# A change to a kernel

A Trainium2 kernel in raw Bass. Each change is traced through the code before it is run; then its result is given, and at the end why.

## The inputs

From the reference program:

~~~python
D_MODEL = 1024
BATCH = 1
SEQ = 512
DEPTH = 1
CHUNK = 64
A_HEADS = D_MODEL // 128
A_HEAD_DIM = 64
A_LEFT_CHUNKS = 8
A_BAND = A_LEFT_CHUNKS + 1
A_MAX_REL = 128
B_HEADS = D_MODEL // 128
B_Q_LORA = D_MODEL // 4
B_KV_LORA = D_MODEL // 8
B_NOPE = 64
B_ROPE = 32
B_V_DIM = 64
B_QK_DIM = B_NOPE + B_ROPE
ROPE_THETA = 10000.0
Q_BLOCK = 128
A_WIDTH = A_HEADS * A_HEAD_DIM
B_WIDTH = B_HEADS * B_V_DIM
D_MIX = A_WIDTH + B_WIDTH
IN_COLS = 3 * A_WIDTH + B_Q_LORA + B_KV_LORA + B_ROPE
D_FF = ((8 * D_MODEL // 3 + 127) // 128) * 128
EPS = 1e-6
NEG_INF = -1e30
CONV_WIDTH = D_MODEL // 2
RWKV_WIDTH = D_MODEL - CONV_WIDTH
RWKV_HEAD = 64
RWKV_HEADS = RWKV_WIDTH // RWKV_HEAD
CONV_K = 31
DECAY_LORA = 64
A_LORA = 64
GATE_LORA = 160
D_FF_2 = 2816
FFN_CONV_K = 3
N_RWKV_IN = 3 * RWKV_WIDTH + DECAY_LORA + A_LORA + GATE_LORA
N_IN = 2 * CONV_WIDTH + N_RWKV_IN
RMS_EPS = 1e-6
LN_EPS = 1e-5
LNX_EPS = 64e-5
_drawn_inputs = setup_inputs
def setup_inputs(seed=0):
    out = dict(first_inputs(seed))
    for name, value in second_inputs(seed + 1).items():
        if name != "x":
            out[name + "_2"] = value
    return out
def setup_inputs(seed=0):
    import zlib
    import numpy as np
    out = dict(_drawn_inputs(seed))
    spreads = {}
    factors = {'mix_norm': 4.59,
     'a_q_norm': 8.0,
     'a_k_norm': 8.0,
     'b_q_lat_norm': 8.0,
     'b_kv_lat_norm': 7.97,
     'b_q_nope_norm': 8.0,
     'b_q_rope_norm': 8.0,
     'b_k_nope_norm': 8.0,
     'b_k_rope_norm': 8.0,
     'ffn2_norm': 2.696,
     'mix_pre_g_2': 2.737,
     'mix_post_g_2': 3.769,
     'conv_dw_b_2': 7.093,
     'conv_ln_g_2': 15.96,
     'conv_ln_b_2': 37.096,
     'w2_2': 5.873,
     'k_k_2': 39.82,
     'k_a_2': 3.992,
     'lnx_g_2': 18.68,
     'lnx_b_2': 50.85,
     'ffn_pre_g_2': 2.869,
     'ffn_post_g_2': 4.144,
     'ffn_dw_b_2': 7.506}
    for name, (base, spread) in spreads.items():
        noise = np.random.default_rng([zlib.crc32(name.encode()), seed]).standard_normal(out[name].shape)
        drawn = base * np.exp(spread * noise) if base else spread * noise
        out[name] = __import__('jax').numpy.asarray(drawn.astype(out[name].dtype))
    for name, factor in factors.items():
        out[name] = (out[name] * factor).astype(out[name].dtype)
    return out
~~~

## The kernel

This version passes the check below. Parts that the changes do not touch are left out, as marked.

~~~python
from contextlib import ExitStack
import numpy as np
import concourse.bass as bass
from concourse import mybir
P = 128
T = 512
NT = T // P
D = 1024
KD = D // P
DFF = 2816
KF = DFF // P
CH = 64
# ... lines 13 to 27 left out
def starts(items):
    at, n = {}, 0
    for name, count in items:
        at[name] = n
        n += count
    return at, n
SLAB_AT, N_SLABS = starts(SLABS)
# ... lines 35 to 71 left out
def constants():
# ... lines 73 to 90 left out
    tables = [np.ascontiguousarray(np.concatenate([np.asarray(c[k]).astype(np.float32) for k, _ in cols], 1))
              for cols in (BOTH_COLS, BLOCK1_COLS, BLOCK2_COLS)]
# ... lines 93 to 96 left out
    rope = np.stack([np.cos(ang).T[j], np.sin(ang).T[j] * sign], 1).astype(np.float32)
    return (*tables, np.ascontiguousarray(rope))
def build(nc, x_in, slabs, ada_in, vec_in, both_in, block1_in, block2_in, rope_in, relb_in, lora_in, g2b_in,
          y_out):
    ctx = ExitStack()
    with ctx:
        base = -(-nc.sbuf_base // 64) * 64
        cursor = [base]
        def place(name, cols, dt=F32, offset=None):
            if offset is None:
                offset = cursor[0]
                cursor[0] += -(-4 * cols // 32) * 32
            return nc.alloc_sbuf_tensor_at(name, [P, cols], dt, offset=offset)
# ... lines 110 to 115 left out
        tmp_t = place("tmp", 6 * T)
        vec_t, both_t = place("vec", N_VEC), place("both", N_BOTH)
# ... lines 118 to 120 left out
        mod_t, small_t = place("mod", 48 + 32), place("small", 256)
# ... lines 122 to 127 left out
        tmp = tiles(tmp_t, 6)
        act_hi, act_lo = tiles(acth_t, KF), tiles(actl_t, KF)
        def slot(name, at, n, dt=F32, w=T):
            assert at * T + n * w <= 2 * KF * T, name
            return tiles(place(name, n * w, dt, offset=arena + 4 * T * at), n, w)
        qa, ka, qn, kn = slot("qa", 0, 4), slot("ka", 4, 4), slot("qn", 8, 4), slot("kn", 12, 4)
        qr, kr, va = slot("qr", 16, 2), slot("kr", 18, 1), slot("va", 19, 4)
        cq, ckv = slot("cq", 23, 2), slot("ckv", 25, 1)
        cq_hi, cq_lo = slot("cq_hi", 26, 2, F32R), slot("cq_lo", 28, 2, F32R)
        ckv_hi, ckv_lo = slot("ckv_hi", 30, 1, F32R), slot("ckv_lo", 31, 1, F32R)
        rope, vb, relb = slot("rope", 32, 2), slot("vb", 34, 4), slot("relb", 38, 2)
        adaw = slot("adaw", 40, 2, w=SLAB)
        probT = slot("probT", 23, 8)
        prob = slot("prob", 31, 3)
        arena_t = place("in_arena", 2 * KF * T, offset=arena)
        in_arena = tiles(arena_t, 2 * KF)
        in_h = tiles(place("in_h", 2 * KD * T, offset=h_at), 2 * KD)
# ... lines 145 to 151 left out
        g2b, lora_act2 = g2b_t, tmp[:, 5, :]
# ... lines 153 to 155 left out
        mid_a = slot("mid_a", 0, KD)
        mid_h = tiles(place("mid_h", KD * T, offset=h_at), KD)
        bank_pair = [ctx.enter_context(nc.psum_tensor(f"banks{i}", [P, 2 * T], F32)) for i in range(4)]
        bank = [bank_pair[i // 2][:, T * (i % 2):T * (i % 2) + T] for i in range(8)]
        def vec(k, j=0, n=1):
            return vec_t[:, VEC_AT[k] + j:VEC_AT[k] + j + n]
        def const(k):
            for t, at, cols in ((both_t, BOTH_AT, BOTH_COLS), (block1_t, BLOCK1_AT, BLOCK1_COLS),
                                (block2_t, BLOCK2_AT, BLOCK2_COLS)):
                if k in at:
                    return t[:, at[k]:at[k] + dict(cols)[k]]
        ident = const("ident")
        mod = mod_t[:, 0:48]
        gs = {"mixpre": mod_t[:, 48:56], "ffnpre": mod_t[:, 56:64]}
        gp = {"mixpost": mod_t[:, 64:72], "ffnpost": mod_t[:, 72:80]}
        shf = {"mixpre": mod_t[:, 0:8], "ffnpre": mod_t[:, 24:32]}
# ... lines 172 to 177 stand in the diff
        def S(name):
            if name not in sems:
                sems[name] = ctx.enter_context(nc.semaphore(name))
            return sems[name]
# ... lines 182 to 185 left out
            return both[:, :, g, CH * c:CH * c + CH]
        def made_at(half, name, g):
            _, b, part, parts = RK_PLAN[half, name, g]
# ... lines 189 to 194 stand in the diff
            return t64.unsqueeze(1).to_broadcast([P, NC, CH])
        block = ctx.enter_context(nc.Block())
        @block.sync
        def _(sp):
            for h in range(2):
                sp.dma_start(xT[:, 4 * h:4 * h + 4, :], x_in[:, 4 * h:4 * h + 4, :]).then_inc(S(f"x_in{h}"), 16)
            for dst, src in ((both_t, both_in), (vec_t, vec_in), (block1_t, block1_in)):
                sp.dma_start(dst[:, :], src).then_inc(S("tables_in"), 16)
# ... lines 203 to 228 left out
        def _(pe):
            mm = nc.tensor.matmul
            def passes(out, hi, lo, rhs_hi, rhs_lo, start, stop):
                mm(out, hi, rhs_hi, start=start, stop=False, skip_group_check=True)
                mm(out, hi, rhs_lo, start=False, stop=False, skip_group_check=True)
                return mm(out, lo, rhs_hi, start=False, stop=stop, skip_group_check=True)
# ... lines 235 to 254 left out
            def spread(out, cols, heads):
                w = P // heads
                for t in range(NT):
                    for e in range(heads):
                        c = cols[:, heads * t + e:heads * t + e + 1].to_broadcast([P, w])
                        if heads == 1:
                            last = nc.tensor.transpose(out[:, P * t:P * t + P], c, ident)
                        else:
                            last = mm(out[w * e:w * e + w, P * t:P * t + P], c, ident, start=True, stop=True,
                                      skip_group_check=True)
                return last
            def norm_stats(name):
                q = NORMS.index(name)
                pe.wait_ge(S("norm_acc"), 6 * q + 6)
                stat(bank[7], tmp[:, 4, :], const("ones"), True, 1).then_inc(S("norm_stat"), 1)
                pe.wait_ge(S("norm_square"), 8 * q + 8)
                stat(bank[7], tmp[:, 1, :], const("ones"), False, 1).then_inc(S("norm_stat"), 1)
            def norm_spread(name):
                q = NORMS.index(name)
                pe.wait_ge(S("norm_rs"), q + 1)
                spread(bank[6], n_rs, 1).then_inc(S("norm_spread"), 1)
# ... lines 276 to 278 left out
            def gate_up(name, o, norm):
                at = SLAB_AT[name]
                def pair(i, u, wait_k=None):
                    pe.wait_ge(S("ff_product"), i * 2 + (o + u + 1))
                    for m in range(2):
                        n = 2 * u + m
                        product(bank[n], i * 4 + (at + n), (at + n) % RING, h_hi, h_lo,
# ... lines 286 to 291 left out
            def down(name, o, done, done_at, norm):
                at = SLAB_AT[name]
                for m in range(KD):
                    if m >= 4:
                        pe.wait_ge(S(done), done_at + m - 3)
                    elif name == "down3":
# ... lines 298 to 300 left out
                    for s, (k0, k1) in enumerate(DOWN_CUT):
                        n = at + 3 * m + s
# ... lines 303 to 313 left out
            def head_stat(name, bk, col, mask, width, start):
                pe.wait_ge(S("hd_square"), raw_n[0] + 1)
                stat(bank[bk][:, col:col + NT * width], tmp[:, raw_n[0] % 2, :], const(mask)[:, 0:width], start, width)\
                    .then_inc(S("hd_stat"), 1)
                raw_n[0] += 1
# ... lines 319 to 326 stand in the diff
                         ("kr0", 7, 8, "quarter", 1, False)] + \
                        [(IN1_RAW[4 + j], 5, 8 * j, "head2", 2, j == 0) for j in range(8)]
            pe.wait_ge(S("norm_std"), 2)
            for m in range(16):
                if m < 12:
                    if m >= 4:
                        pe.wait_ge(S("in1_raw"), m - 3)
                    product(bank[m % 4], at + m, (at + m) % RING, h_hi, h_lo, wait_k=after_norm("mix") if m == 0 else None)\
                        .then_inc(S("slab_done"), 1)
                else:
                    pe.wait_ge(S("w_split"), at + m + 1)
                    for k in (2 * (m - 12), 2 * (m - 12) + 1):
                        for t in range(NT):
# ... lines 340 to 345 stand in the diff
                if m == 6:
                    pe.wait_ge(S("hd_rs"), 1)
                    head_spread(hd_rs["lat"][:, 0:4], 1)
                    head_spread(hd_rs["lat"][:, 4:8], 1)
                if m == 7:
                    head_spread(hd_rs["lat"][:, 8:12], 1)
            for t in range(14):
# ... lines 353 to 365 left out
                pe.wait_ge(S("in1_raw"), 16 + t - 3)
                for k in ks:
                    w = slice(P * (first + k), P * (first + k) + P)
                    if t < 10:
                        last = passes(bank[t % 4], w_hi[:, r, w], w_lo[:, r, w], a_hi[:, k, :], a_lo[:, k, :],
                                      k == 0, k == len(ks) - 1)
# ... lines 372 to 377 stand in the diff
                        spec = (i * 8, "head2", 2)
                    elif i < 6:
                        spec = (32 + 16 * (i - 4), "head4", 4)
# ... lines 381 to 406 stand in the diff
                qs = slice(P * q, P * q + P)
                if h < 8:
                    mm(out[:, 0:L], qa[e64, j, qs], ka[e64, j, 0:L], start=True, stop=True).then_inc(S("scores"), 1)
                    return
                e32 = slice(32 * (h % 4), 32 * (h % 4) + 32)
                mm(out[:, 0:L], qn[e64, j, qs], kn[e64, j, 0:L], start=True, stop=False, skip_group_check=True)
                mm(out[:, 0:L], qr[e32, (h - 8) // 4, qs], kr[e32, 0, 0:L], start=False, stop=False,
                   skip_group_check=True, tile_position=(32 * (h % 4), 0))
                e1 = slice(32 * (h % 4), 32 * (h % 4) + 1)
                mm(out[:, L - CH:L], const("maskq")[e1, :], const("maskk")[e1, :], start=False, stop=True,
                   skip_group_check=True, tile_position=(32 * (h % 4), 0)).then_inc(S("scores"), 1)
            def turn(s):
# ... lines 419 to 421 left out
                for kt in range(s % NT + 1):
                    last = nc.tensor.transpose(bank[3 + s % 2][:, P * kt:P * kt + P], prob[:, s % 3, P * kt:P * kt + P], ident)
                last.then_inc(S("turned"), 1)
            def values(h):
                pe.wait_ge(S("probT"), NT * h + NT)
                if h % 2 == 0 and h >= 4:
                    pe.wait_ge(S("o_lo"), h // 2 - 1)
                v = va if h < 8 else vb
                for kt in range(NT):
                    last = mm(bank[5 + (h // 2) % 2][CH * (h % 2):CH * (h % 2) + CH, P * kt:T],
                              v[:, kt, CH * (h % 8):CH * (h % 8) + CH], probT[:, NT * (h % 2) + kt, P * kt:T],
                              start=kt == 0, stop=kt == NT - 1, skip_group_check=True)
                last.then_inc(S("values"), 1)
            for s in range(16 * NT + 2):
                if s < 16 * NT:
# ... lines 437 to 442 stand in the diff
            def short(name, done, done_at, wait_k, norm):
                at = SLAB_AT[name]
                for m in range(KD):
                    if m >= 4:
                        pe.wait_ge(S(done), done_at + m - 3)
                    product(bank[m % 4], at + m, (at + m) % RING, h_hi, h_lo, wait_k=wait_k if m == 0 else None)\
# ... lines 449 to 451 left out
            pe.wait_ge(S("probT"), 16 * NT)
# ... lines 453 to 457 left out
            at = SLAB_AT["in2"]
            def project(m):
                if m >= 4:
                    pe.wait_ge(S("in2_raw"), m - 3 if m <= 18 else 16 + (m - 19) // 2)
                product(bank[m % 4], at + m, (at + m) % RING, h_hi, h_lo, wait_k=after_norm("mixpre") if m == 0 else None)\
# ... lines 463 to 472 left out
            def made_in(pairs, name, g, half):
                b, _ = free_banks(name, g, half)
                for i, (lhs, rhs) in enumerate(pairs):
                    for c in range(NC):
                        for e in range(2):
                            r = const("eye64")[CH * e:CH * e + CH, :] if rhs is None else chunk(rhs, e, g, c)
                            last = mm(bank[b][CH * e:CH * e + CH, CH * c:CH * c + CH], chunk(lhs, e, g, c), r,
# ... lines 480 to 491 left out
            def lora_products(half):
                for n in range(6 * half, 6 * half + 6):
# ... lines 494 to 501 left out
                    if i < 2:
                        r = slice(CH * i, CH * i + CH)
                        mm(out[:, :], lora[r, 0, fs], lora_act[r, 0, :], start=True, stop=True).then_inc(S("lora_mm"), 1)
                    else:
                        mm(out[:, :], lora[:, 1, fs], lora_act[:, 1, :], start=True, stop=False)
                        mm(out[:, :], g2b[0:32, fs], lora_act2[0:32, :], start=False, stop=True).then_inc(S("lora_mm"), 1)
            def key_norms(half):
                for g in range(2):
# ... lines 510 to 512 left out
                    mm(bank[6 + g][:, :], const("block"), tmp[:, g, :], start=True, stop=True).then_inc(S("rk_kst"), 1)
            def bonus_sum(half, g):
                pe.wait_ge(S("rk_bz"), 2 * half + g + 1)
                pe.wait_ge(S("lora_out"), 6 * half + 6)
                mm(bank[4 + g][:, :], const("block"), mR[:, g, :], start=True, stop=True).then_inc(S("rk_bsum"), 1)
            def recurrence(half):
# ... lines 519 to 602 left out
                for g in range(2):
                    pe.wait_ge(S("rk_dsq"), 2 * half + g + 1)
                    mm(bank[6 + g][:, :], const("block"), tmp[:, g, :], start=True, stop=True).then_inc(S("rk_dst"), 1)
# ... lines 606 to 618 left out
            def made_plain(name, lhs, rhs, g, half):
                b, _ = free_banks(name, g, half)
                out = bank[b]
                mm(out[:, :], lhs, rhs[:, g, :], start=True, stop=True).then_inc(S("rk_mm"), 1)
# ... lines 623 to 627 left out
            def conv_stats():
                for j in range(4):
                    pe.wait_ge(S("conv_square"), j + 1)
                    stat(bank[7], tmp[:, j, :], const("ones"), j == 0, 1).then_inc(S("conv_stat"), 1)
            def conv_spread():
                pe.wait_ge(S("conv_rs"), 1)
                pe.wait_ge(S("conv_d"), 4)
                spread(bank[6], n_rs, 1).then_inc(S("conv_spread"), 1)
# ... lines 636 to 657 left out
            at = SLAB_AT["up"]
            def up_pair(i, u, wait_k=None):
                for m in range(2):
                    n = 2 * u + m
                    pe.wait_ge(S("taps"), i * 4 + (n + 1))
                    product(bank[n], i * 4 + (at + n), (at + n) % RING, h_hi, h_lo,
# ... lines 664 to 671 left out
        def _(act):
            f = nc.scalar.activation
            def norm_squares(name, src, wait=None):
                q = NORMS.index(name)
                for j in range(KD):
# ... lines 677 to 680 left out
                    f(tmp[:, j % 2 if j else 4, :], src[:, j, :], ACT.Square).then_inc(S("norm_square"), 1)
                act.wait_ge(S("norm_stat"), 2 * q + 2)
                f(n_std, bank[7][:, 0:4], ACT.Sqrt, bias=EPS, scale=1.0 / D).then_inc(S("norm_std"), 1)
            def norm_hi(name):
                for j in range(KD):
                    act.wait_ge(S("norm_t"), 8 * SCALED_AT[name] + j + 1)
                    if name in shf:
                        f(h_hi[:, j, :], tmp[:, 4 + j % 2, :], ACT.Identity, bias=shf[name][:, j:j + 1]).then_inc(S("norm_hi"), 1)
                    else:
                        f(h_hi[:, j, :], tmp[:, 4 + j % 2, :], ACT.Copy).then_inc(S("norm_hi"), 1)
            def gate_up(name, o):
                at = SLAB_AT[name]
                with act.Fori(0, KF // 2) as i:
                    for u in range(2):
                        act.wait_ge(S("slab_done"), i * 4 + (at + 2 * u + 2))
                        act.wait_ge(S("ff_product"), i * 2 + (o + u + 1))
                        f(tmp[:, 2 + u, :], bank[2 * u][:, :], ACT.Silu).then_inc(S("silu"), 1)
            norm_squares("ffn1", xT, lambda j: act.wait_ge(S(f"x_in{j // 4}"), 16) if j % 4 == 0 else None)
            norm_hi("ffn1")
            gate_up("gu1", 0)
            norm_squares("mix", xT, lambda j: act.wait_ge(S("x_new"), j + 1))
            act.wait_ge(S("slab_done"), SLAB_AT["in1"])
            act.dma_start(rope, rope_in).then_inc(S("rope_in"), 16)
            for h in range(2):
                act.dma_start(relb[:, h, :], relb_in[h]).then_inc(S(f"relb_in{h}"), 16)
            act.dma_start(silc, ada_in[48]).then_inc(S("c_in"), 16)
            for a in range(2):
                act.dma_start(adaw[:, a, :], ada_in[a]).then_inc(S(f"ada_in{a}"), 16)
            norm_hi("mix")
            act.wait_ge(S("c_in"), 16)
            f(silc, silc, ACT.Silu).then_inc(S("silu_c"), 1)
            def next_modulation(a):
                if a + 2 < 48:
                    act.wait_ge(S("ada_sum"), a + 1)
                    act.dma_start(adaw[:, a % 2, :], ada_in[a + 2]).then_inc(S(f"ada_in{a % 2}"), 16)
            raw = {"cq0": cq[:, 0, :], "cq1": cq[:, 1, :], "ckv0": ckv[:, 0, :], "kr0": kr[:, 0, :]}
            for j in range(4):
                raw |= {f"qa{j}": qa[:, j, :], f"ka{j}": ka[:, j, :], f"qn{j}": qn[:, j, :], f"kn{j}": kn[:, j, :]}
            raw |= {"qr0": qr[:, 0, :], "qr1": qr[:, 1, :]}
            for i, name in enumerate(IN1_RAW + LATENT_RAW):
                act.wait_ge(S("in1_raw"), i + 1 if i < 12 else i + 5)
# ... lines 722 to 728 stand in the diff
                    f(hd_rs["lat"][:, 0:4], bank[7][:, 0:4], ACT.Sqrt, bias=EPS, scale=1.0 / 256).then_inc(S("hd_std"), 1)
                    f(hd_rs["lat"][:, 4:8], bank[7][:, 4:8], ACT.Sqrt, bias=EPS, scale=1.0 / 128).then_inc(S("hd_std"), 1)
                    f(hd_rs["lat"][:, 8:12], bank[7][:, 8:12], ACT.Sqrt, bias=EPS, scale=1.0 / 32).then_inc(S("hd_std"), 1)
# ... lines 732 to 737 stand in the diff
                    f(up[:, 0:32], bank[7][:, 0:32], ACT.Sqrt, bias=EPS, scale=1.0 / 64).then_inc(S("hd_std"), 1)
                    f(up[:, 32:64], bank[7][:, 32:64], ACT.Sqrt, bias=EPS, scale=1.0 / 32).then_inc(S("hd_std"), 1)
                    f(up[:, 64:96], bank[7][:, 64:96], ACT.Sqrt, bias=EPS, scale=1.0 / 64).then_inc(S("hd_std"), 1)
            def softmax(s):
                h, q = divmod(s, NT)
                L = P * (q + 1)
                act.wait_ge(S("row_nmax"), s + 1)
                if s >= 3:
# ... lines 746 to 751 left out
            def keep_turned(s):
                h, q = divmod(s, NT)
# ... lines 754 to 756 left out
                n = NT * (h % 2)
# ... lines 758 to 762 left out
            for s in range(16 * NT + 2):
                if s < 16 * NT:
                    softmax(s)
                if s >= 2:
                    keep_turned(s - 2)
                    h, q = divmod(s - 2, NT)
                    if q == 3 and h < 6:
                        act.wait_ge(S("row_nmax"), NT * (h + 1))
                        act.dma_start(relb[:, h % 2, :], relb_in[h + 2]).then_inc(S(f"relb_in{h % 2}"), 16)
                    if q % 2:
                        next_modulation(16 + 2 * h + q // 2)
# ... lines 774 to 795 left out
            def move(name, dst, g, half, scale=1.0):
                act.wait_ge(S("rk_mm"), RK_PLAN[half, name, g][0])
                f(rows(dst, g), made_at(half, name, g), ACT.Copy, scale=scale).then_inc(S("rk_" + name), 1)
# ... lines 799 to 804 left out
            def lora_outs(half):
                for g in range(2):
                    G = 2 * half + g
                    for i, (dst, bias) in enumerate(((rk_w, "w0"), (rk_a, "a0"), (rk_g, None))):
                        act.wait_ge(S("lora_mm"), 3 * G + i + 1)
                        src = bank[4 + (3 * G + i) % 2][:, :]
                        if bias:
                            f(dst[:, g, :], src, ACT.Sigmoid, bias=vec(bias, G)).then_inc(S("lora_out"), 1)
                        else:
                            if half:
                                act.wait_ge(S("rk_out"), 2)
                            f(dst[:, g, :], src, ACT.Copy).then_inc(S("lora_out"), 1)
            def key_squares(half):
                for g in range(2):
                    act.wait_ge(S("rk_kk"), 2 * half + g + 1)
                    f(tmp[:, g, :], mP[:, g, :], ACT.Square).then_inc(S("rk_ksq"), 1)
# ... lines 821 to 829 left out
            def recurrence(half):
# ... lines 831 to 854 left out
                if half:
                    for j in range(4):
                        act.wait_ge(S("conv_d"), j + 1)
                        f(tmp[:, j, :], conv_out[:, j, :], ACT.Square).then_inc(S("conv_square"), 1)
# ... lines 859 to 865 left out
                for g in range(2):
                    move("d", mQ, g, half)
                    act.wait_ge(S("rk_d"), 2 * half + g + 1)
                    f(tmp[:, g, :], mQ[:, g, :], ACT.Square).then_inc(S("rk_dsq"), 1)
# ... lines 870 to 895 left out
            for j in range(4):
                act.wait_ge(S("conv_t"), j + 1)
                f(conv_out[:, j, :], conv_out[:, j, :], ACT.Silu, bias=vec("conv_ln_b", j)).then_inc(S("conv_silu"), 1)
# ... lines 899 to 901 left out
            with act.Fori(0, KF // 2) as i:
                for u in range(2):
                    act.wait_ge(S("up_product"), i * 2 + (u + 1))
                    for m in range(2):
                        n = 2 * u + m
                        act.wait_ge(S("slab_done"), i * 4 + (SLAB_AT["up"] + n + 1))
                        w2 = vec_t[:, bass.ds(i * 12 + (VEC_AT["ffn_dw_w"] + 3 * n + 2), 1)]
                        b = vec_t[:, bass.ds(i * 4 + (VEC_AT["ffn_dw_b"] + n), 1)]
                        f(tmp[:, n, :], bank[n][:, :], ACT.Identity, bias=b, scale=w2).then_inc(S("tap2"), 1)
                    act.wait_ge(S("taps"), i * 4 + (4 + 2 * u + 1))
                    f(tmp[:, 2 * u, :], tmp[:, 2 * u, :], ACT.Silu).then_inc(S("up_silu"), 1)
            norm_squares("ffnpost", mid_h, lambda j: act.wait_ge(S("mid_h"), j + 1))
        @block.vector
        def _(dve):
            v = nc.vector
            step = [0]
            def link(ins):
                step[0] += 1
                ins.then_inc(S("vector_step"), 1)
                dve.wait_ge(S("vector_step"), step[0])
            def sum_squares(name, j):
# ... lines 923 to 928 left out
                v.tensor_tensor(tmp[:, 4, :], tmp[:, 4, :], tmp[:, j % 2, :], ALU.add).then_inc(S("norm_acc"), 1)
            def norm_rs(name):
                q = NORMS.index(name)
                dve.wait_ge(S("norm_std"), q + 1)
                v.reciprocal(n_rs, n_std).then_inc(S("norm_rs"), 1)
# ... lines 934 to 961 left out
            def hidden(i, u, o, product):
                t = tmp[:, 4 + u, :]
                at = i * 2 + u
                dve.wait_ge(S(product), i * 2 + ((o if product == "ff_product" else 0) + u + 3))
                hi = acth_t[:, bass.ds(at * T, T)]
                v.tensor_copy(hi, t).then_inc(S("act_hi"), 1)
                dve.wait_ge(S("act_hi"), i * 2 + (o + u + 1))
                v.tensor_tensor(actl_t[:, bass.ds(at * T, T)], t, hi, ALU.subtract).then_inc(S("act_lo"), 1)
            def gate_up(name, o):
                with dve.Fori(0, KF // 2) as i:
                    for u in range(2):
                        dve.wait_ge(S("silu"), i * 2 + (o + u + 1))
                        dve.wait_ge(S("act_lo"), i * 2 + (o + u + 1))
                        v.tensor_tensor(tmp[:, 4 + u, :], tmp[:, 2 + u, :], bank[2 * u + 1][:, :], ALU.mult)\
                            .then_inc(S("ff_product"), 1)
                        hidden(i, u, o, "ff_product")
            def add_half(o, at, n_slabs, scale, norm):
                for m in range(KD):
                    sum_squares(norm, m - 1)
                    dve.wait_ge(S("slab_done"), at + n_slabs * (m + 1))
                    v.scalar_tensor_tensor(out=xT[:, m, :], in0=bank[m % 4][:, :], scalar=scale, in1=xT[:, m, :],
                                           op0=ALU.mult, op1=ALU.add).then_inc(S("x_new"), 1)
            for name, n in (("ff_product", 2), ("act_lo", 2), ("taps", 4), ("up_product", 2)):
                for _ in range(n):
                    v.memset(small_t[:, 255:256], 0.0).then_inc(S(name), 1)
# ... lines 987 to 989 left out
            dve.wait_ge(S("tables_in"), 48)
            norm_split("ffn1", vec("ffn1_norm", 0, 8))
# ... lines 992 to 998 stand in the diff
                else:
                    dve.wait_ge(S("ada_sum"), a)
                v.tensor_tensor_reduce(out=mod_product, in0=adaw[:, a % 2, :], in1=silc, scale=1.0, scalar=0.0,
                                       op0=ALU.mult, op1=ALU.add, accum_out=mod[:, a:a + 1]).then_inc(S("ada_sum"), 1)
            applied = [0]
# ... lines 1004 to 1010 stand in the diff
            def split_latent(src, hi, lo):
                link(v.tensor_copy(hi, src))
# ... lines 1013 to 1025 stand in the diff
                    v.reciprocal(hd_rs["lat"], hd_rs["lat"]).then_inc(S("hd_rs"), 1)
                if m == 6:
                    dve.wait_ge(S("hd_spread"), 1)
                    link(v.scalar_tensor_tensor(out=cq[:, 0, :], in0=cq[:, 0, :], scalar=vec("b_q_lat_norm", 0),
                                                in1=bank[6][:, :], op0=ALU.mult, op1=ALU.mult))
                    apply(cq[:, 1, :], vec("b_q_lat_norm", 1)).then_inc(S("hd_applied"), 1)
                    dve.wait_ge(S("hd_applied"), 1)
                    for k in range(2):
                        split_latent(cq[:, k, :], cq_hi[:, k, :], cq_lo[:, k, :])
                    apply(ckv[:, 0, :], vec("b_kv_lat_norm")).then_inc(S("hd_applied"), 1)
                    dve.wait_ge(S("hd_applied"), 2)
# ... lines 1037 to 1045 stand in the diff
            for t in range(14):
                if t in (2, 5, 13):
                    dve.wait_ge(S("slab_done"), SLAB_AT["uq"] + (2, 5, 13).index(t) + 1)
                else:
# ... lines 1050 to 1077 stand in the diff
                dve.wait_ge(S("scores"), s + 1)
                if s >= 4:
                    dve.wait_ge(S("probs"), s - 3)
                if h < 8:
# ... lines 1082 to 1085 left out
                    link(v.tensor_tensor_reduce(out=prob[:, s % 3, 0:L], in0=bank[s % 3][:, 0:L],
                                                in1=relb[:, h % 2, T - L:T], scale=1.0, scalar=LOWEST,
                                                op0=ALU.add, op1=ALU.max, accum_out=row_max[:, c:c + 1]))
                    v.tensor_scalar(row_nmax[:, c:c + 1], row_max[:, c:c + 1], -1.0, None, ALU.mult).then_inc(S("row_nmax"), 1)
# ... lines 1090 to 1092 left out
            def normalise(s):
                L, c = P * (s % NT + 1), s % 4
                dve.wait_ge(S("probs"), s + 1)
                link(v.reciprocal(row_sum[:, c:c + 1], row_sum[:, c:c + 1]))
# ... lines 1097 to 1101 left out
            for s in range(16 * NT + 3):
                if s < 16 * NT:
                    score_max(s)
                if 1 <= s <= 16 * NT:
# ... lines 1106 to 1111 stand in the diff
                        out_lo(h // 2 - 1)
            out_lo(7)
            dve.wait_ge(S("ada_sum"), 48)
            link(v.tensor_tensor(mod, mod, vec("ada_b", 0, 48), ALU.add))
            v.scalar_tensor_tensor(out=gs["mixpre"], in0=mod[:, 8:16], scalar=1.0, in1=vec("mix_pre_g", 0, 8),
                                   op0=ALU.add, op1=ALU.mult)
            v.scalar_tensor_tensor(out=gs["ffnpre"], in0=mod[:, 32:40], scalar=1.0, in1=vec("ffn_pre_g", 0, 8),
                                   op0=ALU.add, op1=ALU.mult)
            v.tensor_tensor(gp["mixpost"], mod[:, 16:24], vec("mix_post_g", 0, 8), ALU.mult)
            v.tensor_tensor(gp["ffnpost"], mod[:, 40:48], vec("ffn_post_g", 0, 8), ALU.mult).then_inc(S("mod_ready"), 1)
            add_half(8, SLAB_AT["out1"], 1, 1.0, "ffn2")
            norm_split("ffn2", vec("ffn2_norm", 0, 8))
# ... lines 1124 to 1126 left out
            for j in range(KD):
                v.scalar_tensor_tensor(out=xT[:, j, :], in0=xT[:, j, :], scalar=vec("final_norm", j), in1=bank[6][:, :],
# ... lines 1129 to 1134 left out
            link(v.tensor_scalar(omka, vec("k_a", 0, 4), -1.0, 1.0, ALU.mult, ALU.add))
            def shifted(m, dst, rows_=slice(0, P)):
                raw = shift[:, m % 2, :]
                dve.wait_ge(S("in2_raw"), m + 1)
                link(v.tensor_tensor(dst, raw[rows_, 3:515], raw[rows_, 4:516], ALU.subtract))
                v.scalar_tensor_tensor(out=dst, in0=dst, scalar=vec("mu", m)[rows_, :], in1=raw[rows_, 4:516],
                                       op0=ALU.mult, op1=ALU.add).then_inc(S("in2_shifted"), 1)
            def move(name, half, g, ins):
                dve.wait_ge(S("rk_mm"), RK_PLAN[half, name, g][0])
                ins(made_at(half, name, g)).then_inc(S("rk_" + name), 1)
            def masked(dst, src, mask, g):
                return v.tensor_tensor(rows(dst, g), src, every_chunk(const(mask)), ALU.mult)
            def shifted_half(half, i):
                shifted(3 + 6 * half + i, (rk_r, rk_k, rk_v)[i // 2][:, 2 * half + i % 2, :])
            def prepare(half, g):
# ... lines 1150 to 1152 left out
                v.tensor_scalar(mP[:, g, :], k_, vec("k_k", G), None, ALU.mult).then_inc(S("rk_kk"), 1)
# ... lines 1154 to 1171 left out
            def convolve(n):
                for k, j in taps[:n]:
                    w, src = vec("conv_w", CONV_K * j + k), conv_in[:, j, 2 + k:2 + k + T]
                    if k == 0:
                        dve.wait_ge(S("in2_raw"), 15 + j + 1)
                        v.tensor_scalar(conv_out[:, j, :], src, w, vec("conv_b", j), ALU.mult, ALU.add).then_inc(S("conv"), 1)
# ... lines 1178 to 1182 left out
            def recurrence(half):
# ... lines 1184 to 1194 left out
                for g in range(2):
# ... lines 1196 to 1198 left out
                    v.tensor_tensor(rows(mR, g), rows(mP, g), every_chunk(const("eye64")), ALU.add).then_inc(S("rk_r0"), 1)
# ... lines 1200 to 1235 left out
                if half:
                    dve.wait_ge(S("conv_std"), 1)
                    v.reciprocal(n_rs, n_std).then_inc(S("conv_rs"), 1)
# ... lines 1239 to 1303 left out
            with dve.Fori(0, KF // 2) as i:
                for u in range(2):
# ... lines 1306 to 1317 left out
                    v.tensor_tensor(tmp[:, 4 + u, :], tmp[:, 2 * u, :], tmp[:, 2 * u + 1, :], ALU.mult).then_inc(S("up_product"), 1)
# ... lines 1319 to 1329 left out
def _layout(inp):
# ... lines 1331 to 1342 left out
    kr = win[:, 1920:1952]
# ... lines 1344 to 1352 left out
    cols = [rw[:, 1536:1664], rw[:, 1664:1792], np.concatenate([rw[:, 1792:1824], zero], 1)]
# ... lines 1354 to 1387 left out
    relb = w["a_rel_bias"][:, rel]
    relb = np.where(((c >= 448) & (p < CH))[None], np.float32(-1e30), relb)
    both, block1, block2, rope = constants()
# ... lines 1391 to 1408 left out
~~~

## The check

Each version is built for the chip and then run in the instruction-level simulator with its race detector on. The run must end, and the outputs must be finite and agree with the reference within bounds. A version can fail by a data race, a semaphore race, a deadlock, NaN or inf, wrong values, a read of memory that it has not written, or a refusal by the build. The simulator fills memory that was never written with NaN and refuses most reads of bytes that still belong to an earlier tile. The race detector takes semaphore waits and drains, with what follows from them, as order. Queue order serves between TensorE's matmuls and transposes, except in the row-tile case below; on another engine it does not order a compute instruction's write after an earlier compute instruction's read, whatever the distance. It also counts as data races, when nothing orders them, two engines on one PSUM bank and 32-partition quadrant, reads included; two matmuls from different row tiles of one tiling mode into one bank and quadrant; and two Pool instructions in which different Q7 cores both read or both write the same 16 partitions, the cores being counted from each operand's start partition. A wait on an engine's compute instruction covers its earlier compute instructions. Most reads of SBUF or PSUM bytes last written under another tensor's name are refused, padding included.

## Change 1, to the kernel above

~~~diff
--- before.py
+++ after.py
@@ -172,6 +172,7 @@
         n_std, n_rs = small_t[:, 0:4], small_t[:, 4:8]
         silc, mod_product = tmp_t[:, 2 * T:4 * T], tmp_t[:, 4 * T:6 * T]
         hd_rs = {"lat": small_t[:, 16:28], "main": small_t[:, 28:92], "up": small_t[:, 92:188]}
+        gain_q = small_t[:, 200:203]
         row_max, row_nmax, row_sum = small_t[:, 188:192], small_t[:, 192:196], small_t[:, 196:200]
         d_end, omka = small_t[:, 216:232], small_t[:, 232:236]
         sems = {}
@@ -189,6 +190,8 @@
             if parts == 1:
                 return bank[b].rearrange("p (c t) -> p c t", c=NC)
             return bank_pair[b // 2][:, :].rearrange("p (c n t) -> p c n t", c=NC, n=2)[:, :, part, :]
+        def spread_bank(r):
+            return 7 if r >= 11 else 6 if r % 2 == 0 else 4
         def rows(m, g=slice(None)):
             return m[:, g, :].rearrange("p (c t) -> p c t", c=NC)
         def every_chunk(t64):
@@ -319,8 +322,8 @@
             def head_spread(cols, heads):
                 r = spread_n[0]
                 if r >= 2:
-                    pe.wait_ge(S("hd_applied"), r - 1)
-                spread(bank[6 if r % 2 == 0 else 4], cols, heads).then_inc(S("hd_spread"), 1)
+                    pe.wait_ge(S("hd_applied"), r - 1 if r < 12 else r)
+                spread(bank[spread_bank(r)], cols, heads).then_inc(S("hd_spread"), 1)
                 spread_n[0] += 1
             at = SLAB_AT["in1"]
             stats_in1 = [("cq0", 7, 0, "ones", 1, True), ("cq1", 7, 0, "ones", 1, False), ("ckv0", 7, 4, "ones", 1, False),
@@ -340,6 +343,10 @@
                             if k == 0:
                                 pe.wait_ge(S("in1_raw"), 9 + t)
                             last = turned_passes(bank[t], h_hi, h_lo, k, t, (at + m) % RING, k % 2, k == 0, k == KD - 1)
+                        for j in {2: (0,), 3: (1,), 4: (2,), 5: (3,), 6: (4, 5)}.get(k, ()):
+                            if j == 0:
+                                pe.wait_ge(S("hd_rs"), 2)
+                            head_spread(hd_rs["main"][:, 8 * j:8 * j + 8], 2)
                     last.then_inc(S("slab_done"), 1)
                 if 1 <= m <= 12:
                     head_stat(*stats_in1[m - 1])
@@ -372,6 +379,8 @@
                     else:
                         last = turned_passes(bank[t % 4], a_hi, a_lo, 0, t - 10, r, 1, True, True)
                 last.then_inc(S("slab_done" if t in (2, 5, 13) else "latent_mm"), 1)
+                if t < 2:
+                    head_spread(hd_rs["main"][:, 48 + 8 * t:56 + 8 * t], 2)
                 if 1 <= t <= 10:
                     i = t - 1
                     if i < 4:
@@ -381,26 +390,26 @@
                     else:
                         spec = (64 + 8 * (i - 6), "head2", 2)
                     head_stat(LATENT_RAW[i], 7, *spec, i == 0)
-            pe.wait_ge(S("hd_rs"), 2)
-            for j in range(8):
-                head_spread(hd_rs["main"][:, 8 * j:8 * j + 8], 2)
-            pe.wait_ge(S("hd_rs"), 3)
-            for j in range(4):
-                head_spread(hd_rs["up"][:, 8 * j:8 * j + 8], 2)
-            for j in range(2):
-                head_spread(hd_rs["up"][:, 32 + 16 * j:48 + 16 * j], 4)
-            for j in range(4):
-                head_spread(hd_rs["up"][:, 64 + 8 * j:72 + 8 * j], 2)
-            for j, (m, need) in enumerate(((qr[:, 0, :], 16), (qr[:, 1, :], 17), (kr[:, 0, :], 17))):
-                pe.wait_ge(S("hd_applied"), need)
-                pe.wait_ge(S("in1_raw"), 30)
-                mm(bank[j], const("swap"), m, start=True, stop=True).then_inc(S("swapped"), 1)
+            def late_norm(j):
+                if j < 10:
+                    if j == 0:
+                        pe.wait_ge(S("hd_rs"), 3)
+                    at, heads = (8 * j, 2) if j < 4 else (32 + 16 * (j - 4), 4) if j < 6 else (64 + 8 * (j - 6), 2)
+                    head_spread(hd_rs["up"][:, at:at + NT * heads], heads)
+                    return
+                m = (qr[:, 0, :], qr[:, 1, :], kr[:, 0, :])[j - 10]
+                pe.wait_ge(S("hd_applied"), 21)
+                if j > 10:
+                    pe.wait_ge(S("roped"), j - 10)
+                mm(bank[7], const("swap"), m, start=True, stop=True).then_inc(S("swapped"), 1)
             def scores(s):
                 h, q = divmod(s, NT)
                 e, j, out = h % 2, (h % 8) // 2, bank[s % 3]
                 L, e64 = P * (q + 1), slice(CH * e, CH * e + CH)
                 if s == 0:
-                    pe.wait_ge(S("hd_applied"), 21)
+                    pe.wait_ge(S("hd_applied"), 11)
+                    pe.wait_ge(S("in1_raw"), 30)
+                if h == 8 and q == 0:
                     pe.wait_ge(S("roped"), 3)
                 if s >= 3:
                     pe.wait_ge(S("probs"), s - 2)
@@ -437,6 +446,8 @@
                     scores(s)
                 if s >= 2:
                     turn(s - 2)
+                    if s % 2 and s <= 27:
+                        late_norm((s - 3) // 2)
                     if (s - 2) % NT == 0 and s > 2:
                         values((s - 2) // NT - 1)
             values(15)
@@ -722,7 +733,7 @@
                 if i >= 2:
                     act.wait_ge(S("hd_stat"), i - 1)
                 f(tmp[:, i % 2, :], raw[name], ACT.Square).then_inc(S("hd_square"), 1)
-                if i < 16:
+                if i < 12:
                     next_modulation(i)
                 if i == 3:
                     act.wait_ge(S("hd_stat"), 4)
@@ -732,6 +743,8 @@
                 if i == 11:
                     act.wait_ge(S("hd_stat"), 12)
                     f(hd_rs["main"], bank[5][:, 0:64], ACT.Sqrt, bias=EPS, scale=1.0 / 64).then_inc(S("hd_std"), 1)
+                    for a in range(12, 16):
+                        next_modulation(a)
                 if i == 21:
                     act.wait_ge(S("hd_stat"), 22)
                     up = hd_rs["up"]
@@ -992,7 +1005,9 @@
             gate_up("gu1", 0)
             add_half(0, SLAB_AT["down1"], 3, 0.5, "mix")
             norm_split("mix", vec("mix_norm", 0, 8))
+            modulated = [0]
             def modulation(a):
+                modulated[0] = a + 1
                 dve.wait_ge(S(f"ada_in{a % 2}"), 16 * (a // 2 + 1))
                 if a == 0:
                     dve.wait_ge(S("silu_c"), 1)
@@ -1004,7 +1019,7 @@
             def apply(dst, gain, scale=None):
                 r = applied[0]
                 dve.wait_ge(S("hd_spread"), r + 1)
-                ins = v.scalar_tensor_tensor(out=dst, in0=dst, scalar=gain, in1=bank[6 if r % 2 == 0 else 4][:, :],
+                ins = v.scalar_tensor_tensor(out=dst, in0=dst, scalar=gain, in1=bank[spread_bank(r)],
                                              op0=ALU.mult, op1=ALU.mult)
                 applied[0] += 1
                 return ins
@@ -1013,13 +1028,22 @@
                 v.tensor_tensor(lo, src, hi, ALU.subtract).then_inc(S("cq_split"), 1)
             dest = [cq[:, 0, :], cq[:, 1, :], ckv[:, 0, :], kr[:, 0, :]] + [qa[:, j, :] for j in range(4)] + \
                    [ka[:, j, :] for j in range(4)] + [va[:, t, :] for t in range(NT)]
-            link(v.tensor_scalar(row_max[:, 0:1], vec("a_q_norm"), 64.0 ** -0.5, None, ALU.mult))
-            link(v.tensor_scalar(row_max[:, 1:2], vec("b_q_nope_norm"), 96.0 ** -0.5, None, ALU.mult))
-            link(v.tensor_scalar(row_max[:, 2:3], vec("b_q_rope_norm"), 96.0 ** -0.5, None, ALU.mult))
+            link(v.tensor_scalar(gain_q[:, 0:1], vec("a_q_norm"), 64.0 ** -0.5, None, ALU.mult))
+            link(v.tensor_scalar(gain_q[:, 1:2], vec("b_q_nope_norm"), 96.0 ** -0.5, None, ALU.mult))
+            link(v.tensor_scalar(gain_q[:, 2:3], vec("b_q_rope_norm"), 96.0 ** -0.5, None, ALU.mult))
             for m in range(16):
+                if m == 12:
+                    modulation(11)
+                    dve.wait_ge(S("hd_std"), 4)
+                    v.reciprocal(hd_rs["main"], hd_rs["main"]).then_inc(S("hd_rs"), 1)
+                    for j in range(4):
+                        apply(qa[:, j, :], gain_q[:, 0:1]).then_inc(S("hd_applied"), 1)
+                        modulation(12 + j)
+                    for j in range(2):
+                        apply(ka[:, j, :], vec("a_k_norm")).then_inc(S("hd_applied"), 1)
                 dve.wait_ge(S("slab_done"), SLAB_AT["in1"] + (m + 1 if m < 12 else 16))
                 v.tensor_copy(dest[m], bank[m % 4][:, :]).then_inc(S("in1_raw"), 1)
-                if 1 <= m < 13:
+                if 1 <= m < 12:
                     modulation(m - 1)
                 if m == 5:
                     dve.wait_ge(S("hd_std"), 3)
@@ -1037,9 +1061,6 @@
                     split_latent(ckv[:, 0, :], ckv_hi[:, 0, :], ckv_lo[:, 0, :])
                 if m == 8:
                     apply(kr[:, 0, :], vec("b_k_rope_norm")).then_inc(S("hd_applied"), 1)
-                if m == 14:
-                    dve.wait_ge(S("hd_std"), 4)
-                    v.reciprocal(hd_rs["main"], hd_rs["main"]).then_inc(S("hd_rs"), 1)
             raw2 = [qn[:, j, :] for j in range(4)] + [qr[:, j, :] for j in range(2)] + [kn[:, j, :] for j in range(4)] + \
                    [vb[:, t, :] for t in range(NT)]
             latent_mm = 0
@@ -1050,28 +1071,30 @@
                     latent_mm += 1
                     dve.wait_ge(S("latent_mm"), latent_mm)
                 v.tensor_copy(raw2[t], bank[t % 4][:, :]).then_inc(S("in1_raw"), 1)
-                if t < 4:
-                    modulation(12 + t)
+                if 1 <= t < 3:
+                    apply(ka[:, t + 1, :], vec("a_k_norm")).then_inc(S("hd_applied"), 1)
             dve.wait_ge(S("hd_std"), 7)
             v.reciprocal(hd_rs["up"], hd_rs["up"]).then_inc(S("hd_rs"), 1)
-            for j in range(4):
-                apply(qa[:, j, :], row_max[:, 0:1]).then_inc(S("hd_applied"), 1)
-            for j in range(4):
-                apply(ka[:, j, :], vec("a_k_norm")).then_inc(S("hd_applied"), 1)
-            for j in range(4):
-                apply(qn[:, j, :], row_max[:, 1:2]).then_inc(S("hd_applied"), 1)
-            for j in range(2):
-                apply(qr[:, j, :], row_max[:, 2:3]).then_inc(S("hd_applied"), 1)
-            for j in range(4):
-                apply(kn[:, j, :], vec("b_k_nope_norm")).then_inc(S("hd_applied"), 1)
-            dve.wait_ge(S("rope_in"), 16)
-            for j, m in enumerate((qr[:, 0, :], qr[:, 1, :], kr[:, 0, :])):
-                dve.wait_ge(S("swapped"), j + 1)
+            def late_norm(j):
+                if j < 10:
+                    if j < 4:
+                        dst, gain = qn[:, j, :], gain_q[:, 1:2]
+                    elif j < 6:
+                        dst, gain = qr[:, j - 4, :], gain_q[:, 2:3]
+                    else:
+                        dst, gain = kn[:, j - 6, :], vec("b_k_nope_norm")
+                    apply(dst, gain).then_inc(S("hd_applied"), 1)
+                    return
+                k = j - 10
+                m = (qr[:, 0, :], qr[:, 1, :], kr[:, 0, :])[k]
+                if k == 0:
+                    dve.wait_ge(S("rope_in"), 16)
+                dve.wait_ge(S("swapped"), k + 1)
                 link(v.tensor_tensor(m, m, rope[:, 0, :], ALU.mult))
-                dve.wait_ge(S("ada_sum"), 16)
-                link(v.tensor_tensor(tmp[:, 4, :], bank[j][:, :], rope[:, 1, :], ALU.mult))
+                dve.wait_ge(S("ada_sum"), modulated[0])
+                link(v.tensor_tensor(tmp[:, 4, :], bank[7], rope[:, 1, :], ALU.mult))
                 v.tensor_tensor(m, m, tmp[:, 4, :], ALU.add).then_inc(S("roped"), 1)
-                dve.wait_ge(S("roped"), j + 1)
+                dve.wait_ge(S("roped"), k + 1)
             def score_max(s):
                 h, q = divmod(s, NT)
                 L, c = P * (q + 1), s % 4
@@ -1106,6 +1129,8 @@
                     normalise(s - 1)
                     if s % 2 == 0:
                         modulation(16 + s // 2 - 1)
+                if s % 2 and 3 <= s <= 27:
+                    late_norm((s - 3) // 2)
                 if s >= 3:
                     h, q = divmod(s - 3, NT)
                     if q == 2 and h >= 2 and h % 2 == 0:
~~~

### Trace

1. The hunks in order.
- `gain_q` takes columns 200:203 of `small_t`.
- `spread_bank(r)` gives bank 7 for r >= 11, else bank 6 (even r) or 4 (odd r).
- PE `head_spread` uses that bank and waits `hd_applied` r from r = 12.
- PE in1 issues six "main" spreads after k = 2..6.
- PE latent loop issues two more at t = 0 and 1.
- The block of ten "up" spreads and three swaps becomes `late_norm(j)`, with swaps into bank 7. `scores(0)` now waits `hd_applied` 11 and `in1_raw` 30; `roped` 3 moves to h = 8.
- PE attention calls `late_norm` at odd s up to 27.
- Act moves modulation loads 12 to 15 to after the "main" Sqrt.
- DVE adds `modulated`, uses `spread_bank`, and writes `gain_q`. It moves the reciprocal and the qa, ka0 and ka1 applies to m = 12, and ka2 and ka3 to t = 1 and 2.
- DVE `late_norm` holds the qn, qr and kn applies and the rotary step, including the `rope_in` wait, and is called at s = 3, 5, ..., 27.

2. Spread numbering. Latents take r = 0..2, qa 3..6, ka 7..10, "up" 11..20, which makes 21 applies. For r = 5, PE waits `hd_applied` 4, met by qa0's apply. For r = 9, at t = 0, it waits 8, met by ka0 at m = 12. For r = 12 it waits 12, so apply 11 has read bank 7 before the overwrite. The counts agree on both sides.

3. Can m = 12 on DVE lock up? `modulation(11)` raises `ada_sum` to 12, and Act's `next_modulation(11)` needs exactly that. Act then needs `hd_stat` 12, which PE issues at m = 12 after waiting `in1_raw` 9..12, reached at m = 11. `hd_std` 4 follows, then `hd_rs` 2, and PE's spread after k = 2 (m = 13) proceeds. `modulation(12)` uses the load from `next_modulation(10)`, 13 that from 11, 14 that from 12 (which wants `ada_sum` 13), and 15 that from 13. PE reaches k = 6 with `hd_applied` 6 and 7 available. No cycle is visible here; the `w_split` producer is left out.

4. Banks during in1 and the latent loop. The accumulating products sit in banks 0..3, the stats in 5 and 7, the spreads in 4 and 6. The first spread in bank 7 (r = 11) follows `hd_rs` 3, hence `hd_std` 7, hence Act's reads of bank 7. `turn` takes banks 3 and 4, `values` 5 and 6. `scores(0)` waiting `hd_applied` 11 covers the last reads of banks 4 and 6. Bank 7 has no other user shown during attention. That closes.

5. `gain_q`: columns 200:203 lie between `row_sum` (to 200) and `d_end` (from 216). Each write goes through `link`, so its completion is waited for before any apply. Moving it off `row_max` is needed, since `score_max(1)` writes column 189 before qn is scaled. A [P, 1] SBUF scalar beside one PSUM input is a legal operand.

6. Attention interleave. At s = 3, PE issues `scores(3)`, `turn(1)`, `late_norm(0)`; DVE does `score_max(3)`, `normalise(2)`, `late_norm(0)`, which waits `hd_spread` 12. `turn(1)` can only depend on work DVE did by s = 2. At s = 23, PE's first swap waits `hd_applied` 21, given by DVE at s = 21. At s = 27 the last swap waits `roped` 2 from s = 25. `scores(32)` waits `roped` 3 from s = 27, which covers the earlier qn, qr and kn applies. No deadlock appears.

7. `tmp[:, 4, :]` in the rotary step shares bytes with `mod_product`. At s = 23 the latest modulation is 16 + 11 - 1 = 26, so `modulated[0]` is 27 and the wait is `ada_sum` 27. The wait on `roped` k + 1 precedes the next modulation. This scratch is ordered.

8. The rotary step's other operand is `rope`, so are its bytes still alive at s = 23? The lines are `slot("rope", 32, 2)`, units 32 and 33, and `prob = slot("prob", 31, 3)`, units 31, 32 and 33. With 2048 bytes per unit, `prob[:, 1, :]` is exactly `rope[:, 0, :]`, and `prob[:, 2, :]` is `rope[:, 1, :]`. The diff changes neither slot.

9. The removed block held `dve.wait_ge(S("rope_in"), 16)` and all three rotary steps before `score_max(0)`, so `rope` was dead when attention began. Now `score_max(1)` on DVE writes `out=prob[:, s % 3, 0:L]` with s = 1, L = 256: the first 1024 bytes of unit 32. `score_max(2)` writes 1536 bytes of unit 33. The first printed wait on `rope_in` comes at s = 23.

10. Does something else order the rope load before the s = 1 write? Act issues `act.dma_start(rope, rope_in)`, which completes only through `rope_in`. The later `relb`, `silc` and `adaw` loads from Act have their own semaphores. The Trainium skill's DMA page says completion is not FIFO per issuing engine, and that the ordering available is the transfer's own completion semaphore. Waits on `ada_in` or `relb_in` therefore say nothing about `rope`. No printed line between the load and s = 1 waits on `rope_in`, so the DMA write and the DVE write to unit 32 are unordered: a data race on every schedule.

11. Later consequences. At s = 23 `link(v.tensor_tensor(m, m, rope[:, 0, :], ALU.mult))` reads bytes last written as `prob` by s = 1, 4, ..., 22, a read that is refused under the name `rope`. If it were allowed, the cosines would be scores or probabilities. The read of `rope[:, 1, :]` at s = 23 would also meet Act's `softmax(23)` working on `prob[:, 2, :]`, since DVE waits `probs` 24 only at s = 24.

12. Other arena overlaps: `probT` (23..30) and `prob[:, 0, :]` (31) cover the cq and ckv splits, whose last PE reads precede `in1_raw` 30. qn, kn, qr, kr, vb and relb lie outside 23..33. `rope` is the only live victim.

13. Weighing: counts, banks and gains hold up, but the rotary tables are overwritten by `prob` before their use. The unordered overwrite of the rope DMA's bytes at s = 1 comes first. The refused read at s = 23 is equally certain but later, and would be first only if the detector let the later Act loads order the rope load. The forecast is a data race.

Verdict before the run: it fails with a data race (chance of passing: 2 in 100).

### Result

The version failed with a data race.

~~~text
RaceCondition: Single-core race (core 0)
READ(rope_78) without proper synchronization with prior op WRITE(prob_83) which is DVE instruction #368, but this READ is only synchronized with DVE instructions through #367.
Prior Instruction I-9353 : DVE TensorScalarPtr wait:S[vector_step]>=54 out=[dt.float32@prob_83_set+512:[[1536, 128], [1, 384]]] in=[dt.float32@prob_83_set+512:[[1536, 128], [1, 384]], dt.float32@small_61_set+198:[[256, 128], [1, 1]]] op0=AluOpType.mult reverse0=False op1=AluOpType.bypass reverse1=False apply_transpose=False is_tensor_scalar_addr=False is_scalar_tensor_tensor=False is_tensor_tensor_scan=False negate_second_output=False  update:S[probs_normed]++1
Current Instruction I-9356 : DVE TensorTensor wait:S[swapped]>=1 out=[dt.float32@qr_69_set:[[1024, 128], [1, 512]]] in=[dt.float32@qr_69_set:[[1024, 128], [1, 512]], dt.float32@rope_78_set:[[1024, 128], [1, 512]]] op=AluOpType.mult  update:S[vector_step]++1
~~~

## Trying a fix

Steps 8 and 11 found this clash. `prob_83_set+512` with count 384 is `prob[:, 1, 0:384]`, written by `normalise(22)` as #368. `late_norm(10)` at s = 23 reads `rope[:, 0, :]` there. The tables need bytes that attention leaves alone; `tmp` rows 0 and 1 qualify after `hd_stat` 22.

~~~diff
--- before.py
+++ after.py
@@ -136,5 +136,5 @@
         cq_hi, cq_lo = slot("cq_hi", 26, 2, F32R), slot("cq_lo", 28, 2, F32R)
         ckv_hi, ckv_lo = slot("ckv_hi", 30, 1, F32R), slot("ckv_lo", 31, 1, F32R)
-        rope, vb, relb = slot("rope", 32, 2), slot("vb", 34, 4), slot("relb", 38, 2)
+        rope, vb, relb = tmp[:, 0:2, :], slot("vb", 34, 4), slot("relb", 38, 2)
         adaw = slot("adaw", 40, 2, w=SLAB)
         probT = slot("probT", 23, 8)
@@ -712,5 +712,4 @@
             norm_squares("mix", xT, lambda j: act.wait_ge(S("x_new"), j + 1))
             act.wait_ge(S("slab_done"), SLAB_AT["in1"])
-            act.dma_start(rope, rope_in).then_inc(S("rope_in"), 16)
             for h in range(2):
                 act.dma_start(relb[:, h, :], relb_in[h]).then_inc(S(f"relb_in{h}"), 16)
@@ -752,4 +751,5 @@
                     f(up[:, 32:64], bank[7][:, 32:64], ACT.Sqrt, bias=EPS, scale=1.0 / 32).then_inc(S("hd_std"), 1)
                     f(up[:, 64:96], bank[7][:, 64:96], ACT.Sqrt, bias=EPS, scale=1.0 / 64).then_inc(S("hd_std"), 1)
+                    act.dma_start(rope, rope_in).then_inc(S("rope_in"), 16)
             def softmax(s):
                 h, q = divmod(s, NT)
~~~

Act issues the load after `hd_stat` 22, so every head square in `tmp` rows 0 and 1 has been written and read. DVE still waits `rope_in` 16, and the next writes, the "ffn2" squares, follow `x_new`, hence the last `roped`. `silc` and `mod_product` hold rows 2 to 5, so no space is added. The risk is a left-out attention line that uses rows 0 or 1, or a later fault not yet reached. A pass is likely. Chance of passing: 85 in 100.

The patched version passed the check.

The run confirms that the patched version passes in the simulator; it was not run on a chip. The patch cures the fault: the tables no longer share bytes with `prob`. It gives up the early `rope` load, which now waits for `hd_stat` 22, and keeps the rest of the change. That attention leaves `tmp` rows 0 and 1 alone rested on left-out lines, as the forecast allowed.

## Why change 1 failed

A table must stay in bytes that no other buffer writes until its last read. Before the change DVE waited `rope_in` and finished the three rotary steps before `score_max(0)`, so the sharing was harmless. The message counts the DVE read as unordered after an earlier DVE write, so queue order does not settle it, and the Trainium skill's VectorE page says DRAIN does not make it safe. On a chip, a wait alone would leave probabilities in place of cosines.

The trace in hindsight. Step 8 decided it and holds: `prob` covers `rope`, now live during attention. The root is right, the pair forecast as the first report is not.

Step 1: "modulation loads 12 to 15" is false as a numbering of loads: `next_modulation(a)` loads `ada_in[a + 2]`, so 14 to 17. Step 13: the overwrite "at s = 1 comes first" is false: the report is the rotary read at s = 23 against `normalise(22)`. Step 11 named that read, but as refused rather than racing.

Step 10 calls the DMA and the s = 1 write "a data race on every schedule"; that is false: the report names a later pair, with the read at s = 23, which DVE reaches only after its s = 1 write. Its "say nothing about `rope`" is too strong: a semaphore increment of a DMA lands after the earlier writes of the same DMA engine, so a full count from a later load covers `rope` on every engine that both loads use. Step 11's clash with `softmax(23)` was never reported. The patched version has neither, since `rope` no longer shares bytes with `prob`. Step 3 left the `w_split` producer unseen; the passing run shows no lock-up there.

To carry over. When a change moves the use of a preloaded table later into a loop, compare the table's slot range with every buffer that the loop writes, and check that the loop does not reuse those bytes before the last read.
